# A change to a kernel

A Trainium2 kernel in Tile for eight cores. Each change is traced through the code before it is run; then its result is given, and at the end why.

## The inputs

From the reference program:

~~~python
D_MODEL = 1024
BATCH = 1
SEQ = 1024
DEPTH = 1
HEAD_DIM = 64
RET_HEADS = 8
DSA_HEADS = 8
RET_WIDTH = RET_HEADS * HEAD_DIM
DSA_WIDTH = DSA_HEADS * HEAD_DIM
MIX_WIDTH = RET_WIDTH + DSA_WIDTH
IDX_HEADS = 8
IDX_DIM = 64
TOPK_MAX = 256
RET_CHUNK = 128
Q_BLOCK = 128
D_FF = 2816
CONV_WIDTH = 3
ROPE_THETA = 10000.0
EPS = 1e-6
IN_SIZES = (RET_WIDTH, RET_WIDTH, RET_WIDTH, RET_WIDTH,
            DSA_WIDTH, HEAD_DIM, HEAD_DIM,
            IDX_HEADS * IDX_DIM, IDX_DIM, IDX_HEADS)
IN_WIDTH = 4 * RET_WIDTH + DSA_WIDTH + 2 * HEAD_DIM + IDX_HEADS * IDX_DIM + IDX_DIM + IDX_HEADS
kernel_name = "hymba_retention_dsa_convglu_sandwich"
_drawn_inputs = setup_float32
def setup_float32(seed: int = 0) -> dict:
    key = jax.random.key(0)
    ks = jax.random.split(key, 11)
    f32 = jnp.float32
    nrm = lambda k, shape, scale: jax.random.normal(k, shape, f32) * scale
    gain = lambda k: 1.0 + 0.02 * jax.random.normal(k, (DEPTH, D_MODEL), f32)
    return {
        "x": jax.random.normal(ks[0], (BATCH, SEQ, D_MODEL), f32),
        "mix_norm_pre": gain(ks[1]),
        "mix_norm_post": gain(ks[2]),
        "w_in": nrm(ks[3], (DEPTH, D_MODEL, IN_WIDTH), D_MODEL ** -0.5),
        "w_out": nrm(ks[4], (DEPTH, MIX_WIDTH, D_MODEL), MIX_WIDTH ** -0.5),
        "ffn_norm_pre": gain(ks[5]),
        "ffn_norm_post": gain(ks[6]),
        "w_up": nrm(ks[7], (DEPTH, D_MODEL, 2 * D_FF), D_MODEL ** -0.5),
        "conv_w": nrm(ks[8], (DEPTH, CONV_WIDTH, 2 * D_FF), CONV_WIDTH ** -0.5),
        "conv_b": nrm(ks[9], (DEPTH, 2 * D_FF), 0.01),
        "w_down": nrm(ks[10], (DEPTH, D_FF, D_MODEL), D_FF ** -0.5),
    }
def setup_float32(seed=0):
    import zlib
    import numpy as np
    out = dict(_drawn_inputs(seed))
    spreads = {}
    factors = {'mix_norm_post': 3.387, 'ffn_norm_pre': 3.242, 'ffn_norm_post': 4.76, 'conv_b': 6.842}
    for name, (base, spread) in spreads.items():
        noise = np.random.default_rng([zlib.crc32(name.encode()), seed]).standard_normal(out[name].shape)
        drawn = base * np.exp(spread * noise) if base else spread * noise
        out[name] = __import__('jax').numpy.asarray(drawn.astype(out[name].dtype))
    for name, factor in factors.items():
        out[name] = (out[name] * factor).astype(out[name].dtype)
    return out
def setup_inputs():
    return {k: jnp.asarray(v).astype(jnp.bfloat16) for k, v in setup_float32(0).items()}
~~~

## The kernel

This version passes the check below. Parts that the changes do not touch are left out, as marked.

~~~python
import contextlib
import numpy as np
import ml_dtypes
import concourse.bass as bass
from concourse import mybir
from concourse.replica_groups import PhysicalAddress, get_dma_mask_from_physical, logical_to_physical_core_id
BF = mybir.dt.bfloat16
F16 = mybir.dt.float16
F32 = mybir.dt.float32
ALU = mybir.AluOpType
ACT = mybir.ActivationFunctionType
PSUM = bass.MemoryType.PSUM
GROUP = [list(range(8))]
ROUNDS = 7
HALF = -512.0
NEG = -1e30
HIDDEN = -6e4
C_COS, C_SIN, C_POS, C_BRK, C_CAP, C_EI, C_GS, C_W = 0, 32, 64, 65, 67, 68, 84, 92
C_COC = C_W + 15 * ROUNDS
C_SIC, C_XI, C_KAP, C_COEF, C_END = C_COC + 32, C_COC + 64, C_COC + 72, C_COC + 80, C_COC + 112
UNITS = (((7, 0, 512, 0), (7, 512, 512, 512)), ((6, 0, 512, 0), (6, 512, 384, 512), (0, 0, 128, 896)),
         ((5, 0, 512, 0), (5, 512, 256, 512), (1, 0, 256, 768)), ((4, 0, 512, 0), (4, 512, 128, 512), (2, 0, 384, 640)),
         ((3, 0, 512, 0),))
SPANS = (((7, 0, 1024),), ((6, 0, 896), (0, 896, 128)), ((5, 0, 768), (1, 768, 256)), ((4, 0, 640), (2, 640, 384)), ((3, 0, 512),))
def input_shard_spec():
    return {"x": (None, ("core_a", "core_b", "hbm"), None)}
def _tables():
    inv = np.float32(10000.0) ** (-np.arange(0, 64, 2, dtype=np.float32) / np.float32(64))
    ang = np.arange(1024, dtype=np.float32)[:, None] * inv[None]
    lg = np.log(1.0 - 2.0 ** (-5.0 - np.arange(8, dtype=np.float64)))
    loc = np.arange(128, dtype=np.float64)
    p = np.arange(128)
    rows = np.zeros((1024, C_END), np.float32)
    for n in range(8):
        sl = slice(n * 128, (n + 1) * 128)
        t = 128 * (p // 16) + 16 * n + p % 16
        rows[sl, C_COS:C_COS + 32] = np.cos(ang[t])
        rows[sl, C_SIN:C_SIN + 32] = np.sin(ang[t])
        rows[sl, C_POS] = t
        rows[sl, C_BRK] = 1.0 / np.maximum(t + 1 - 255, 1.0)
        rows[sl, C_BRK + 1] = 1.0 / 256
        rows[sl, C_CAP] = np.where(t < 256, -5.5e4, 3e38)
        rows[sl, C_EI:C_EI + 16] = p[:, None] % 16 == np.arange(16)
        rows[sl, C_GS:C_GS + 8] = p[:, None] // 16 == np.arange(8)
        rows[sl, C_COC:C_COC + 32] = np.cos(ang[sl])
        rows[sl, C_SIC:C_SIC + 32] = np.sin(ang[sl])
        rows[sl, C_XI:C_XI + 8] = np.exp(lg[None] * (loc[:, None] + 1.0))
        rows[sl, C_KAP:C_KAP + 8] = np.exp(-lg[None] * (loc[:, None] + 1.0)) * 64 ** -0.5
        for m in range(n):
            for pr in range(4):
                for half in range(2):
                    c = np.exp(lg[2 * pr + half] * 128.0 * (n - m))
                    a = n * 128 + half * 64
                    rows[a:a + 64, C_COEF + m * 4 + pr] = c
    for r in range(ROUNDS):
        w = 4.0 ** -(r + 1)
        for s, (sign, i) in enumerate(((1, 1), (-1, 2), (1, 3))):
            c = C_W + (s * ROUNDS + r) * 5
            rows[:, c:c + 3] = sign * w
            rows[:, c + 3] = -sign * w * (0.75 * i if r + 2 < ROUNDS else 0.5)
            if r + 1 == ROUNDS:
                rows[:, c:c + 4] = 2 * w, 0, 0, -2 * w
    return rows
def root_of(arm):
    first = arm.logical - arm.logical % 8
    phys = logical_to_physical_core_id(first, arm.node_id_4)
    return PhysicalAddress.from_phys(phys, node_id=arm.node_id_4)
def eight(src, dst):
    mask, n = get_dma_mask_from_physical(src, dst), 0
    for b in range(16):
        if mask >> b & 1:
            n += 1
            if n > 8:
                mask &= ~(1 << b)
    return mask
def kernel(tc, ins, outs):
    nc = tc.nc
    out = outs[0]
    PE, V, A, G, S = nc.tensor, nc.vector, nc.scalar, nc.gpsimd, nc.sync
# ... lines 80 to 82 left out
    def after(inst, earlier, cls=mybir.DependencyClass.Sync):
        tc.add_manual_dep(inst.ins, earlier.ins.name,
                          mybir.DependencyInfo(cls, mybir.DependencyReason.DATA), reason="bulk loads in turn")
    bulk_q = []
    def bulk(o, i, behind=None):
        d = S.dma_start(out=o, in_=i)
        if len(bulk_q) >= 3:
            after(d, bulk_q[-3])
        if behind is not None:
            after(d, behind)
        bulk_q.append(d)
        return d
    ORD = {mybir.EngineType.PE, mybir.EngineType.Activation, mybir.EngineType.DVE, mybir.EngineType.SP, mybir.EngineType.Pool}
    with contextlib.ExitStack() as es:
        cst = es.enter_context(tc.tile_pool(name="cst", bufs=1))
        wk = es.enter_context(tc.tile_pool(name="wk", bufs=1))
        at_cm = tc.tile_pool(name="at", bufs=1)
        at = at_cm.__enter__()
        ps_cm = tc.tile_pool(name="ps", bufs=1, space=PSUM)
# ... lines 102 to 104 left out
        def big():
            return ps.tile([128, 1024], F32, name="big", tag="big", bufs=2)
        def sm(dt=F32):
            return ps.tile([128, 512] if dt == F32 else [128, 1024], dt, name="sm", tag="sm", bufs=4)
        A.preload_act_table_set("natural_log_exp_and_others")
        xc = at.tile([128, 1024], BF, name="xc")
        S.dma_start(out=xc[:], in_=ins["x"][0])
        xb = wk.tile([128, 1024], BF, name="xb")
# ... lines 113 to 120 left out
        gb = cst.tile([128, 4, 1024], BF, name="gb")
        A.dma_start(out=gb[:, 0], in_=ins["mix_norm_pre"][0:1, :].to_broadcast([128, 1024]))
        idh = cst.tile([128, 128], F16, name="idh")
        A.dma_start(out=idh[:], in_=idh_d[:, :])
        tab = cst.tile([128, C_END], F32, name="tab")
        S.dma_start(out=tab[:], in_=tab_d[bass.ds(pid * 128, 128), :])
        w_in = ins["w_in"][0].rearrange("(k p) c -> p k c", p=128)
        wi = wk.tile([128, 8, 3272], BF, name="wi", tag="wbig")
# ... lines 129 to 131 left out
        for c0 in (2688, 2944, 512):
            bulk(wi[:, :, c0:c0 + 256], w_in[:, :, c0:c0 + 256])
        eps6 = cst.tile([128, 3], F32, name="eps6")
# ... lines 135 to 137 left out
        fz = at.tile([128, 512], BF, name="fz")
        V.memset(fz[:], 0.0)
        iot = at.tile([128, 1024], F32, name="iot", tag="t4", bufs=3)
        G.iota(iot[:], [[1, 1024]], base=0, channel_multiplier=0, allow_small_or_imprecise_dtypes=True)
        iotp = at.tile([128, 128], F32, name="iotp")
        G.iota(iotp[:], [[1, 128]], base=0, channel_multiplier=-1, allow_small_or_imprecise_dtypes=True)
        def warm(n, lhs, rhs):
            f = sm()
            for _ in range(n):
                PE.matmul(f[:], lhs, rhs, start=True, stop=True)
        def rstd(ss, n, k, name):
            t = wk.tile([128, k], F32, name=name + "a")
            A.activation(t[:], ss, ACT.Ln, scale=1.0 / n, bias=eps6[:, 0:1])
            r = wk.tile([128, k], F32, name=name + "r")
            last = A.activation(r[:], t[:], ACT.Exp, scale=-0.5)
            return r, last
        def t4(src, k0):
            p = sm(F16)
            for k in range(4):
                PE.transpose(p[:, k * 128:(k + 1) * 128], src[:, (k0 + k) * 128:(k0 + k + 1) * 128], idh[:])
            return p[:, 0:512].rearrange("p (k r) -> p k r", k=4)
        warm(11, fz[:, 0:128], fz[:])
        junk = at.tile([128, 1024], BF, name="junk", tag="pr", bufs=2)
        ss0 = at.tile([128, 2], F32, name="ss0")
        A.activation(junk[:], xc[:], ACT.Square, accum_out=ss0[:, 0:1])
        xg = at.tile([128, 1024], F32, name="xg", tag="t4", bufs=3)
        V.tensor_tensor(xg[:], xc[:], gb[:, 0], ALU.mult)
        r0, _ = rstd(ss0[:, 0:1], 1024, 1, "r0")
        xs = at.tile([128, 1024], F16, name="xs", tag="t2b", bufs=2)
        hTc = at.tile([128, 8, 128], F16, name="hTc")
# ... lines 168 to 171 left out
        xg2 = at.tile([128, 1024], F32, name="xg2", tag="t4", bufs=3)
        G.tensor_tensor(xg2[:], xb[:], gb[:, 0], ALU.mult)
        A.activation(junk[:], xb[:], ACT.Square, accum_out=ss0[:, 1:2])
        r02, _ = rstd(ss0[:, 1:2], 1024, 1, "r02")
        xs2 = at.tile([128, 1024], F16, name="xs2", tag="t2b", bufs=2)
        hTs = at.tile([128, 8, 128], F16, name="hTs")
        warm(3, fz[:, 0:128], fz[:])
        def proj(dst, c0, n, h=None):
            h = hTs if h is None else h
            for k in range(8):
                PE.matmul(dst, h[:, k, :], wi[:, k, c0:c0 + n], start=(k == 0), stop=(k == 7))
        tabs = (tab[:, C_COS:C_COS + 32], tab[:, C_SIN:C_SIN + 32])
        tabc = (tab[:, C_COC:C_COC + 32], tab[:, C_SIC:C_SIC + 32])
        def rope_mul(E, src, H, name, tag, bufs, cs):
            t1 = at.tile([128, H, 2, 32], F32, name=name + "t1", tag=tag, bufs=bufs)
            t2 = at.tile([128, H, 2, 32], F32, name=name + "t2", tag=tag, bufs=bufs)
            for t, tb in ((t1, cs[0]), (t2, cs[1])):
                tb = tb.unsqueeze(1).unsqueeze(1) if len(tb.shape) == 2 else tb.unsqueeze(2)
                E.tensor_tensor(t[:], src, tb.to_broadcast([128, H, 2, 32]), ALU.mult)
            return t1[:], t2[:]
        def rope_add(E, dst, t12):
            t1, t2 = t12
            E.tensor_tensor(dst[:, :, 0:32], t1[:, :, 0], t2[:, :, 1], ALU.subtract)
            E.tensor_tensor(dst[:, :, 32:64], t1[:, :, 1], t2[:, :, 0], ALU.add)
        def halves(p):
            return p.rearrange("p (h t d) -> p h t d", t=2, d=32)
        def heads(p):
            return p[:, 0:512].rearrange("p (h d) -> p h d", h=8)
        wg = at.tile([128, 1152], F16, name="wg", tag="wg")
        G.memset(wg[:], 0.0)
        pk = sm()
# ... lines 203 to 206 left out
        ks2 = at.tile([128, 2, 64], F16, name="ks2")
        rope_add(V, ks2, rope_mul(V, halves(pk[:, 0:128]), 2, "kr", "t2k", 3, tabc))
        pay = at.tile([128, 192], F16, name="pay")
# ... lines 210 to 215 left out
        ev = at.tile([128, 8, 192], F16, name="ev")
        with tc.collective(replica_groups=GROUP, shared_outs=[ev[:]], sems=1) as cc:
            (recv,) = cc.sems
            inc = cc.remote_dma_broadcast_einops(ev[:], pay[:], remote_sem=recv, repeat="R p f -> S p R f")
            cc.wait_inc(recv, inc, acquire=[ev[:]])
        rtab = []
        for w, col in ((0, C_XI), (1, C_KAP)):
            cs = []
            for a in range(2):
                t = at.tile([128, 8, 32], F32, name=f"rtab{w}{a}")
# ... lines 226 to 229 left out
        rep = at.tile([128, 8, 8, 16], BF, name="rep")
        G.tensor_copy(rep[:], idh[:].rearrange("p (g i) -> p g i", g=8).unsqueeze(2).to_broadcast([128, 8, 8, 16]))
        for i, c0 in enumerate((768, 2048, 2304, 1024, 1280, 0, 256, 1536, 1792)):
            bulk(wi[:, :, c0:c0 + 256], w_in[:, :, c0:c0 + 256], behind=payw if i == 0 else None)
        wo = cst.tile([128, 8, 1024], BF, name="wo")
# ... lines 235 to 239 left out
        idb = cst.tile([128, 128], BF, name="idb")
        bulk(idb[:], idb_d[:, :])
        cA = cst.tile([88, 128], BF, name="cA")
        bulk(cA[0:44, :], ins["conv_b"][0].rearrange("(t p) -> t p", p=128))
        bulk(cA[44:88, :], ins["conv_w"][0, 2].rearrange("(t p) -> t p", p=128))
        cB = cst.tile([88, 128], BF, name="cB")
# ... lines 246 to 248 left out
        NCH = 11
        wus = [None] * NCH
        def load_up(ci, pool, behind=None):
            tgu = pool.tile([128, 2, 8, 256], BF, name=f"wu{ci}", tag=f"wu{ci}")
            for gu in range(2):
                c0 = 2816 * gu + ci * 256
                bulk(tgu[:, gu], w_up[:, :, c0:c0 + 256], behind=behind)
            wus[ci] = tgu
        NRES = 4
        for ci in range(NRES):
            load_up(ci, cst)
        def pe_t2(src, j0):
            p = sm(F16)
            for j in range(2):
                PE.transpose(p[:, j * 128:(j + 1) * 128], src[:, 2 * (j0 + j):2 * (j0 + j) + 2].rearrange("p a b -> p (a b)"), idh[:])
            return p[:, 0:256].rearrange("p (j r) -> p j r", j=2)
        def pe_t4(src):
            p = sm(F16)
            for j in range(4):
                PE.transpose(p[:, j * 128:(j + 1) * 128], src[:, 2 * j:2 * j + 2].rearrange("p a b -> p (a b)"), idh[:])
            return p[:, 0:512].rearrange("p (j r) -> p j r", j=4)
        piw = sm()
        proj(piw[:, 0:8], 3264, 8)
        iws = at.tile([128, 8], F32, name="iws")
        V.tensor_copy(iws[:], piw[:, 0:8])
        pq = []
# ... lines 275 to 277 left out
        maskb = at.tile([128, 1024], BF, name="maskb", tag="mb")
        wmx = at.tile([128, 1], F32, name="wmx")
# ... lines 280 to 283 left out
        ei = tab[:, C_EI:C_EI + 16].unsqueeze(1).to_broadcast([128, 8, 16])
        gs = at.tile([128, 8], F16, name="gs")
        V.tensor_copy(gs[:], tab[:, C_GS:C_GS + 8])
        lw = at.tile([128, 8, 16], F16, name="lw", tag="t1k", bufs=2)
        V.tensor_tensor(lw[:], ei, iws[:].unsqueeze(2).to_broadcast([128, 8, 16]), ALU.mult)
        iqs = at.tile([128, 8, 64], F16, name="iqs", tag="iqr")
        iqT = at.tile([128, 8, 8, 16], F16, name="iqT", tag="iqs0")
        def half_rope(c):
            rope_add(V, iqs[:, 4 * c:4 * c + 4], rope_mul(V, halves(pq[c][:, 0:256]), 4, f"qr{c}", "t1k", 2, tabs))
        def half_turn(c):
            p = sm(F16)
            for h in range(4):
                PE.transpose(p[0:64, h * 128:(h + 1) * 128], iqs[:, 4 * c + h], idh[:])
            (V.tensor_copy if c == 0 else A.copy)(iqT[0:64].rearrange("p g h i -> p h g i")[:, 4 * c:4 * c + 4],
                                                  p[0:64, 0:512].rearrange("p (h g i) -> p h g i", h=4, g=8))
        rqs = at.tile([128, 16, 64], F16, name="rqs")
        rv = at.tile([128, 8, 64], F16, name="rv")
        rg = at.tile([128, 512], F32, name="rg", tag="t2b", bufs=2)
        eg = at.tile([128, 512], F32, name="eg")
        spay = at.tile([128, 4, 64], BF, name="spay")
        sev = at.tile([128, 8, 4, 64], BF, name="sev")
        aqT = at.tile([128, 8, 8, 16], F16, name="aqT")
        rT = at.tile([128, 2, 4, 128], F16, name="rT")
        sc0 = at.tile([128, 8, 128], F16, name="sc0", tag="iqs0")
        rosr = at.tile([128, 8, 64], F16, name="rosr")
        of = at.tile([128, 8, 64], F32, name="of", tag="t2b", bufs=2)
        st = {}
        def project(c0, h=hTc):
            p = sm()
            proj(p[:], c0, 512, h)
            return p
        def side(w, p):
            rf = at.tile([128, 512], F32, name="rf", tag="rf", bufs=2)
            A.copy(rf[:], p[:])
            rope_add(G, rqs[:, 8 * w:8 * w + 8], rope_mul(G, halves(rf[:]), 8, f"rr{w}", "t2k", 3, rtab[w]))
        def make_dgc():
            dgc = at.tile([128, 28, 128], F16, name="dgc")
            for c in range(4):
                G.tensor_tensor(dgc[:, 7 * c:7 * c + 7], idh[:].unsqueeze(1).to_broadcast([128, 7, 128]),
                            tab[:, C_COEF + 7 * c:C_COEF + 7 * c + 7].unsqueeze(2).to_broadcast([128, 7, 128]), ALU.mult)
            return dgc
        def step_k():
            side(1, pkk)
            st["dgc"] = make_dgc()
        def step_v():
            A.copy(rv[:], heads(project(1024)))
        def step_q():
            side(0, project(0))
        def step_aq():
            p = project(2048, hTs)
            rf = at.tile([128, 512], F32, name="rf", tag="rf", bufs=2)
            A.copy(rf[:], p[:])
            rope_add(G, aqs, rope_mul(G, halves(rf[:]), 8, "ar", "t2k", 3, tabs))
        def step_aqT(c):
            p = sm(F16)
            for h in range(4):
                PE.transpose(p[64:128, h * 128:(h + 1) * 128], aqs[:, 4 * c + h], idh[:])
            A.copy(aqT[64:128].rearrange("p g h i -> p h g i")[:, 4 * c:4 * c + 4],
                   p[64:128, 0:512].rearrange("p (h g i) -> p h g i", h=4, g=8))
        def step_logits():
            st["lp"] = [logits(0), logits(1)]
        def step_g():
            st["pg"] = project(1536)
        def step_gcopy():
            p = st["pg"]
            A.copy(rg[:], p[:])
            A.activation(eg[:], p[:], ACT.Exp, scale=-1.0)
            G.tensor_scalar(eg[:], eg[:], 1e30, 1.0, ALU.min, ALU.add)
        def step_gate():
            A.activation(eg[:], eg[:], ACT.Ln)
            A.activation(eg[:], eg[:], ACT.Exp, scale=-1.0)
            G.tensor_tensor(eg[:], eg[:], rg[:], ALU.mult)
        def step_state():
            pst = sm()
            for j in range(4):
                PE.matmul(pst[:, j * 128:(j + 1) * 128], rqs[:, 8 + 2 * j:10 + 2 * j].rearrange("p a b -> p (a b)"),
                          rv[:, 2 * j:2 * j + 2].rearrange("p a b -> p (a b)"), start=True, stop=True)
            pst3 = pst[:, 0:512].rearrange("p (j d) -> p j d", j=4)
            A.copy(spay[0:64], pst3[0:64, :, 0:64])
            A.copy(spay[64:128], pst3[64:128, :, 64:128])
            with tc.collective(replica_groups=GROUP, shared_outs=[sev[:]], sems=1) as cc:
                (recv,) = cc.sems
                inc = cc.remote_dma_broadcast_einops(sev[:].rearrange("p r j d -> p r (j d)"), spay[:].rearrange("p j d -> p (j d)"),
                                                     remote_sem=recv, repeat="R p f -> S p R f")
                cc.wait_inc(recv, inc, acquire=[sev[:]])
        def step_kT():
            A.copy(rT[:, 1], pe_t4(rqs[:, 8:16]))
        def step_qT():
            A.copy(rT[:, 0], pe_t4(rqs[:, 0:8]))
        def step_scores(half):
            scr = sm()
            lo = 64 * half
            for j in range(4):
                PE.matmul(scr[:, j * 128:(j + 1) * 128], rT[lo:lo + 64, 1, j, :], rT[lo:lo + 64, 0, j, :], start=True, stop=True)
            hs = slice(4 * half, 4 * half + 4)
            V.tensor_tensor(sc0[:, hs], scr[:].rearrange("p (h c) -> p h c", h=4), c01[:].unsqueeze(1).to_broadcast([128, 4, 128]), ALU.mult)
        def step_prev():
            pp = sm()
            for j in range(4):
                for m in range(7):
                    PE.matmul(pp[:, j * 64:(j + 1) * 64], st["dgc"][:, m * 4 + j, :], sev[:, m, j, :], start=(m == 0), stop=(m == 6))
            pp3 = pp[:, 0:256].rearrange("p (j d) -> p j d", j=4)
            A.copy(prev[0:64, :, 0:64], pp3[0:64])
            A.copy(prev[64:128, :, 64:128], pp3[64:128])
        def step_out():
            po = sm()
            for j in range(4):
                PE.matmul(po[:, j * 128:(j + 1) * 128], rT[:, 0, j, :], prev[:, j, :], start=True, stop=False)
                for half in range(2):
                    h = 2 * j + half
                    PE.matmul(po[:, h * 64:(h + 1) * 64], sc0[:, half * 4 + j, :], rv[:, h, :], start=False, stop=(half == 1))
            A.copy(of[:], heads(po))
            o2 = at.tile([128, 8, 64], F32, name="o2", tag="t2k", bufs=3)
            A.activation(o2[:], heads(po), ACT.Square)
            G.tensor_tensor(of[:], of[:], eg[:].rearrange("p (h d) -> p h d", h=8), ALU.mult)
            st["o2"] = o2
        def step_norm():
            oss = at.tile([128, 8], F32, name="oss")
            V.tensor_reduce(oss[:], st["o2"][:], mybir.AxisListType.X, ALU.add)
            rr, _ = rstd(oss[:], 64, 8, "rr_")
            ros = at.tile([128, 8, 64], F16, name="ros", tag="iqr")
            G.tensor_tensor(ros[:], of[:], rr[:].unsqueeze(2).to_broadcast([128, 8, 64]), ALU.mult)
            with tc.collective(replica_groups=GROUP, shared_outs=[rosr[:]], sems=1) as cc:
                (recv,) = cc.sems
                inc = cc.remote_dma_broadcast_einops(rosr[:].rearrange("p h d -> p (h d)").rearrange_multi_partition("(r i) f -> r i f", r=8),
                                                     ros[:].rearrange("p h d -> p (h d)").rearrange_multi_partition("(s i) f -> s i f", s=8),
                                                     remote_sem=recv, rearrange="R S i f -> S R i f")
                cc.wait_inc(recv, inc, acquire=[rosr[:]])
        half_rope(0)
        pw = sm()
        PE.matmul(pw[:, 0:8], lw[:].rearrange("p h i -> p (h i)"), gs[:], start=True, stop=True)
        warm(6, fz[:, 0:128], fz[:])
        half_turn(0)
        half_rope(1)
        pkk = sm()
        proj(pkk[:, 0:512], 512, 512, hTc)
        half_turn(1)
        step_k()
        V.tensor_tensor(wg[:, 0:1152].rearrange("p (g s) -> p g s", s=144)[:, :, 0:16], ei,
                        pw[:, 0:8].unsqueeze(2).to_broadcast([128, 8, 16]), ALU.mult)
        c01 = cst.tile([128, 128], F16, name="c01")
        def masks():
            V.tensor_scalar(maskb[:], iot[:], tab[:, C_POS:C_POS + 1], HIDDEN, ALU.is_gt, ALU.mult)
            V.tensor_scalar(c01[:], iotp[:], 0.0, None, ALU.is_ge)
        CC = at.tile([128, ROUNDS, 5], F32, name="CC")
        G.memset(CC[:], 1.0)
        prev = at.tile([128, 4, 128], F16, name="prev")
        G.memset(prev[:], 0.0)
        scp = [big()[:, 0:512], big()[:, 0:512]]
        half_units = [tuple(sg for sg in u if (sg[3] < 512) == (half == 0)) for u in UNITS for half in range(2)]
        half_units = [u for u in half_units if u]
        last_of = {sg[1] // 512: (n, sg[0]) for n, u in enumerate(half_units) for sg in u}
        rls = {}
        def blocks(lo, c0, n):
            return ev[lo:lo + 64, c0 // 128:(c0 + n) // 128, 0:128]
        def score(u):
            sp = sm()
            for g, c0, n, off in half_units[u]:
                PE.matmul(sp[:, off % 512:off % 512 + n], iqT[0:64, g].rearrange("p h i -> p (h i)"), blocks(0, c0, n), start=True, stop=True)
            w = sum(sg[2] for sg in half_units[u])
            ra = at.tile([128, 512], F16, name="rl", tag="rl", bufs=6)
            if u % 2 == 0:
                A.activation(ra[:, 0:w], sp[:, 0:w], ACT.Relu, scale=0.125)
            else:
                V.tensor_scalar(ra[:, 0:w], sp[:, 0:w], 0.0, 0.125, ALU.max, ALU.mult)
            rls[u] = ra
        def weigh(u):
            for g, c0, n, off in half_units[u]:
                b, o = c0 // 512, c0 % 512
                PE.matmul(scp[b][:, o:o + n], wg[:, g * 128:(g + 1) * 128], rls[u][:, off % 512:off % 512 + n],
                          start=(g == 7), stop=(last_of[b] == (u, g)))
# ... lines 455 to 462 left out
        isc = at.tile([128, 1024], F16, name="isc")
        ssq = at.tile([128, 3], F32, name="ssq")
# ... lines 465 to 470 left out
        l2 = at.tile([128, 2], F32, name="l2")
        A.activation(l2[:], tab[:, C_BRK:C_BRK + 2], ACT.Ln, scale=ssq[:, 2:3], bias=eps6[:, 1:2])
        sq2 = at.tile([128, 2], F32, name="sq2")
        A.activation(sq2[:], l2[:], ACT.Exp, scale=0.5, bias=eps6[:, 2:3])
        aqs = at.tile([128, 8, 64], F16, name="aqs")
        w0 = at.tile([128, 1], F32, name="w0")
        V.tensor_tensor(w0[:], sq2[:, 0:1], sq2[:, 1:2], ALU.add)
        W = at.tile([128, 3, ROUNDS + 1, 5], F32, name="W")
# ... lines 479 to 482 left out
        junk2 = at.tile([128, 1024], BF, name="junk2", tag="pr", bufs=2)
        o3 = at.tile([128, 3, 5], F32, name="o3")
        mn = at.tile([128, 8], F32, name="mn")
        den = at.tile([128, 8], F32, name="den")
        rden = at.tile([128, 8], F32, name="rden")
        ats = at.tile([128, 8, 2, 64], F16, name="ats", tag="wg")
        selb = at.tile([128, 1024], BF, name="selb", tag="mb")
        def logits(u):
            lp = big()
            for g, c0, n, off in UNITS[u]:
                PE.matmul(lp[:, off:off + n], aqT[64:128, g].rearrange("p h i -> p (h i)"), blocks(64, c0, n), start=(off % 512 == 0), stop=False)
            return lp
        lms, prs, pTs = {}, {}, {}
        def masked(u, lp):
            for g, c0, n, off in UNITS[u]:
                PE.matmul(lp[:, off:off + n], rep[:, g].rearrange("p h i -> p (h i)"), selb[:, c0:c0 + n], start=False, stop=((off + n) % 512 == 0))
            lm = at.tile([128, 1024], F32, name="lm", tag="t4", bufs=3)
            for g, off, w in SPANS[u]:
                V.tensor_scalar(lm[:, off:off + w], lp[:, off:off + w], -0.125, 3e38, ALU.mult, ALU.min, accum_out=mn[:, g:g + 1])
            lms[u] = lm
        def expo(u):
            pr = at.tile([128, 1024], F16, name="pr", tag="pr", bufs=2)
            for g, off, w in SPANS[u]:
                A.activation(pr[:, off:off + w], lms[u][:, off:off + w], ACT.Exp, bias=mn[:, g:g + 1], scale=-1.0, accum_out=den[:, g:g + 1])
            prs[u] = pr
        def turn(u):
            n = sum(w for _, _, w in SPANS[u])
            pt = sm(F16)
            for b in range(0, n, 128):
                PE.transpose(pt[:, b:b + 128], prs[u][:, b:b + 128], idh[:])
            pT = at.tile([128, 1024], F16, name="pT", tag="pT", bufs=2)
            V.tensor_copy(pT[:, 0:n], pt[:, 0:n])
            pTs[u] = pT
        def values(u):
            if u == 0:
                st["pav"] = sm()
            for g, off, w in SPANS[u]:
                for b in range(w // 128):
                    PE.matmul(st["pav"][:, g * 64:(g + 1) * 64], pTs[u][:, off + b * 128:off + (b + 1) * 128], ev[:, b, 128:192],
                              start=(b == 0), stop=(b == w // 128 - 1))
        def scale_out(u):
            for g, _, _ in SPANS[u]:
                V.reciprocal(rden[:, g:g + 1], den[:, g:g + 1])
                V.tensor_scalar(ats[:, g], st["pav"][:, g * 64:(g + 1) * 64].unsqueeze(1).to_broadcast([128, 2, 64]), rden[:, g:g + 1], None, ALU.mult)
        def att_t(u):
            p = sm(F16)
            for n, (g, _, _) in enumerate(SPANS[u]):
                PE.transpose(p[:, n * 128:(n + 1) * 128], ats[:, g].rearrange("p t d -> p (t d)"), idh[:])
            for n, (g, _, _) in enumerate(SPANS[u]):
                q = p[:, n * 128:(n + 1) * 128].rearrange("p (j t i) -> p t j i", t=2, i=16)
                for par, E in ((0, V.tensor_copy), (1, A.copy)):
                    hp_ = slice(64 * par, 64 * par + 64)
                    E(attT[hp_, :, 16 * g:16 * g + 16], q[hp_, par])
        gaps = [(step_aq,), (step_v,), (step_state,), (step_q,), (lambda: step_aqT(0),), (lambda: step_aqT(1), step_g),
                (step_logits, step_gcopy, step_kT, step_qT)]
        def count(r, s):
            V.tensor_scalar(junk[:], isc[:], W[:, s, r, 4:5], -768.0, ALU.is_ge, ALU.add, accum_out=CC[:, r, s:s + 1])
# ... lines 540 to 549 left out
        thr = at.tile([128, 1], F32, name="thr")
        V.tensor_scalar(thr[:], W[:, 0, ROUNDS, 4:5], tab[:, C_CAP:C_CAP + 1], None, ALU.min)
        V.tensor_scalar(selb[:], isc[:], thr[:], NEG, ALU.is_lt, ALU.mult)
        retT = wk.tile([128, 4, 128], F16, name="retT")
        attT = wk.tile([128, 4, 128], F16, name="attT")
        def step_retT():
            V.tensor_copy(retT[:], pe_t4(rosr))
        def outp(ks):
            for k in ks:
                lh = retT[:, k, :] if k < 4 else attT[:, k - 4, :]
                for c in range(2):
                    PE.matmul(pm[c], lh, wo[:, k, c * 512:(c + 1) * 512], start=(k == 0), stop=(k == 7))
# ... lines 562 to 565 left out
        step_scores(1)
        step_gate()
        expo(1)
        steps = {0: (step_prev,), 1: (step_out,), 2: (step_norm,), 3: (), 4: ()}
        for u in range(5):
            turn(u)
            if u + 2 < 5:
                masked(u + 2, logits(u + 2))
            for step in steps[u]:
                step()
            if u + 2 < 5:
                expo(u + 2)
# ... lines 578 to 594 left out
        ff = es.enter_context(tc.tile_pool(name="ff", bufs=1, reuse_waits="tile"))
        wd = wk.tile([128, 22, 1024], BF, name="wd", tag="wbig")
        def load_dn(j0):
            bulk(wd[:, j0:j0 + 2], w_dn[:, j0:j0 + 2])
        for j0 in range(0, 14, 2):
            load_dn(j0)
        HALVES = (slice(0, 512), slice(512, 1024))
        junkf = ff.tile([128, 1024], BF, name="junkf")
        def row_sum(name, srcs):
            ss = ff.tile([128, 3], F32, name=name)
            for c in range(2):
                A.activation(junkf[:, HALVES[c]], srcs[c], ACT.Square, accum_out=ss[:, c:c + 1])
            return ss
        def total(ss):
            V.tensor_tensor(ss[:, 2:3], ss[:, 0:1], ss[:, 1:2], ALU.add)
            return ss[:, 2:3]
# ... lines 611 to 614 left out
        t1 = ff.tile([128, 1024], F32, name="t1", tag="f4", bufs=2)
# ... lines 616 to 618 left out
        r1, _ = rstd(tot1, 1024, 1, "r1")
        h1 = ff.tile([128, 1024], F32, name="h1")
        hg = ff.tile([128, 1024], F32, name="hg", tag="f4", bufs=2)
# ... lines 622 to 633 left out
        cv = cst.tile([128, 4, 44], F32, name="cv")
        A.copy(cv[:, 0:2], pc[:, 0:88].rearrange("p (a t) -> p a t", a=2))
        A.copy(cv[:, 2:4], pc[:, 128:216].rearrange("p (a t) -> p a t", a=2))
        hs = ff.tile([128, 1024], F16, name="hs")
        h2T = ff.tile([128, 8, 8, 18], F16, name="h2T")
        hp = ff.tile([128, 144], F16, name="hp")
# ... lines 640 to 648 left out
        hev = ff.tile([128, 8, 128], F16, name="hev")
# ... lines 650 to 664 left out
        pf_pool = es.enter_context(tc.tile_pool(name="pf", bufs=1, space=PSUM, reuse_waits="tile"))
        pf = [pf_pool.tile([128, 512], F32, name=f"pf{c}") for c in range(2)]
        pend = []
        LAG = 4
        def down(j, hh, c):
            PE.matmul(pf[c][:], hh[:], wd[:, j, HALVES[c]], start=(j == 0), stop=(j == 21))
        for j in range(22):
            w = wus[j // 2]
            jj = j % 2
            pu = pf_pool.tile([128, 512], F32, name="pu", tag="pu", bufs=6)
# ... lines 675 to 679 left out
            for gu in range(2):
# ... lines 681 to 683 left out
                y = ff.tile([128, 128], F32, name=f"y{gu}", tag=f"y{gu}", bufs=6)
# ... lines 685 to 689 left out
            sg = ff.tile([128, 128], F32, name="sg", tag="sg", bufs=4)
            silu = A.activation(sg[:], res[0][:], ACT.Silu)
            hh = ff.tile([128, 128], BF, name="hh", tag="hh", bufs=7)
# ... lines 693 to 706 left out
        t3 = ff.tile([128, 1024], F32, name="t3", tag="f4", bufs=2)
# ... lines 708 to 710 left out
        r3, _ = rstd(tot3, 1024, 1, "r3")
        PIECES = ((0, 384), (384, 640))
        obs, oevs = [], []
        for i, (c0, n) in enumerate(PIECES):
            oev = ff.tile([128, 8, n], BF, name=f"oev{i}", tag=f"wu{NRES + i}")
            G.memset(oev[:], 0.0)
            oevs.append(oev)
        for i, (c0, n) in enumerate(PIECES):
            ob = ff.tile([128, n], BF, name=f"ob{i}")
# ... lines 720 to 733 left out
        for i, (c0, n) in enumerate(PIECES):
# ... lines 735 to 739 left out
~~~

## The check

Each version is built for the chip and then run in the instruction-level simulator with its race detector on. The run must end, and the outputs must be finite and agree with the reference within bounds. A version can fail by a data race, a semaphore race, a deadlock, NaN or inf, wrong values, a read of memory that it has not written, or a refusal by the build. The simulator fills memory that was never written with NaN and refuses most reads of bytes that still belong to an earlier tile. Tile gives a tile its slot at its first write; tiles of one tag take their slots in the order in which the code first writes them, while other ready work may be reordered; a deadlock over slots is found when the kernel is built.

## Change 1, to the kernel above

~~~diff
--- before.py
+++ after.py
@@ -17,11 +17,12 @@
 HIDDEN = -6e4
 C_COS, C_SIN, C_POS, C_BRK, C_CAP, C_EI, C_GS, C_W = 0, 32, 64, 65, 67, 68, 84, 92
 C_COC = C_W + 15 * ROUNDS
-C_SIC, C_XI, C_KAP, C_COEF, C_END = C_COC + 32, C_COC + 64, C_COC + 72, C_COC + 80, C_COC + 112
-UNITS = (((7, 0, 512, 0), (7, 512, 512, 512)), ((6, 0, 512, 0), (6, 512, 384, 512), (0, 0, 128, 896)),
-         ((5, 0, 512, 0), (5, 512, 256, 512), (1, 0, 256, 768)), ((4, 0, 512, 0), (4, 512, 128, 512), (2, 0, 384, 640)),
+C_SIC, C_XI, C_KAP, C_UP, C_DN, C_MSK, C_END = C_COC + 32, C_COC + 64, C_COC + 72, C_COC + 80, C_COC + 84, C_COC + 88, C_COC + 95
+UNITS = (((7, 0, 512, 0), (7, 512, 512, 512)), ((0, 0, 128, 0), (6, 0, 384, 128), (6, 384, 512, 512)),
+         ((1, 0, 256, 0), (5, 0, 256, 256), (5, 256, 512, 512)), ((2, 0, 384, 0), (4, 0, 128, 384), (4, 128, 512, 512)),
          ((3, 0, 512, 0),))
-SPANS = (((7, 0, 1024),), ((6, 0, 896), (0, 896, 128)), ((5, 0, 768), (1, 768, 256)), ((4, 0, 640), (2, 640, 384)), ((3, 0, 512),))
+SPANS = (((7, 0, 1024),), ((0, 0, 128), (6, 128, 896)), ((1, 0, 256), (5, 256, 768)), ((2, 0, 384), (4, 384, 640)), ((3, 0, 512),))
+SLOT = {7: 0, 0: 1, 6: 2, 1: 3, 5: 4, 2: 5, 4: 6, 3: 7}
 def input_shard_spec():
     return {"x": (None, ("core_a", "core_b", "hbm"), None)}
 def _tables():
@@ -46,12 +47,12 @@
         rows[sl, C_SIC:C_SIC + 32] = np.sin(ang[sl])
         rows[sl, C_XI:C_XI + 8] = np.exp(lg[None] * (loc[:, None] + 1.0))
         rows[sl, C_KAP:C_KAP + 8] = np.exp(-lg[None] * (loc[:, None] + 1.0)) * 64 ** -0.5
-        for m in range(n):
-            for pr in range(4):
-                for half in range(2):
-                    c = np.exp(lg[2 * pr + half] * 128.0 * (n - m))
-                    a = n * 128 + half * 64
-                    rows[a:a + 64, C_COEF + m * 4 + pr] = c
+        for pr in range(4):
+            for half in range(2):
+                a = n * 128 + half * 64
+                rows[a:a + 64, C_UP + pr] = np.exp(-lg[2 * pr + half] * 128.0 * n)
+                rows[a:a + 64, C_DN + pr] = np.exp(lg[2 * pr + half] * 128.0 * n)
+        rows[sl, C_MSK:C_MSK + n] = 1.0
     for r in range(ROUNDS):
         w = 4.0 ** -(r + 1)
         for s, (sign, i) in enumerate(((1, 1), (-1, 2), (1, 3))):
@@ -129,7 +130,7 @@
         pida = A.partition_id()
         bulk(wi[:, :, 3200:3272], w_in[:, :, 3200:3272])
         bulk(wi[:, :, 2560:2688], w_in[:, :, 2560:2688])
-        for c0 in (2688, 2944, 512):
+        for c0 in (2688, 2944):
             bulk(wi[:, :, c0:c0 + 256], w_in[:, :, c0:c0 + 256])
         eps6 = cst.tile([128, 3], F32, name="eps6")
         V.memset(eps6[:, 0:1], 1e-6)
@@ -197,8 +198,10 @@
             return p.rearrange("p (h t d) -> p h t d", t=2, d=32)
         def heads(p):
             return p[:, 0:512].rearrange("p (h d) -> p h d", h=8)
+        iqT = at.tile([128, 8, 8, 16], F16, name="iqT", tag="iqs0")
         wg = at.tile([128, 1152], F16, name="wg", tag="wg")
         G.memset(wg[:], 0.0)
+        G.memset(iqT[64:128], 0.0)
         pk = sm()
         proj(pk[:, 0:64], 3200, 64, hTc)
         proj(pk[:, 64:192], 2560, 128, hTc)
@@ -229,7 +232,7 @@
             rtab.append(cs)
         rep = at.tile([128, 8, 8, 16], BF, name="rep")
         G.tensor_copy(rep[:], idh[:].rearrange("p (g i) -> p g i", g=8).unsqueeze(2).to_broadcast([128, 8, 8, 16]))
-        for i, c0 in enumerate((768, 2048, 2304, 1024, 1280, 0, 256, 1536, 1792)):
+        for i, c0 in enumerate((512, 768, 2048, 2304, 1024, 1280, 0, 256, 1536, 1792)):
             bulk(wi[:, :, c0:c0 + 256], w_in[:, :, c0:c0 + 256], behind=payw if i == 0 else None)
         wo = cst.tile([128, 8, 1024], BF, name="wo")
         w_out = ins["w_out"][0].rearrange("(k p) c -> p k c", p=128)
@@ -257,6 +260,15 @@
         NRES = 4
         for ci in range(NRES):
             load_up(ci, cst)
+        CC = at.tile([128, ROUNDS, 5], F32, name="CC")
+        G.memset(CC[:], 1.0)
+        prev = at.tile([128, 4, 128], F16, name="prev")
+        G.memset(prev[:], 0.0)
+        dgm = at.tile([128, 7, 128], F16, name="dgm")
+        G.tensor_tensor(dgm[:], idh[:].unsqueeze(1).to_broadcast([128, 7, 128]),
+                        tab[:, C_MSK:C_MSK + 7].unsqueeze(2).to_broadcast([128, 7, 128]), ALU.mult)
+        aqT = at.tile([128, 8, 8, 16], F16, name="aqT")
+        G.memset(aqT[0:64], 0.0)
         def pe_t2(src, j0):
             p = sm(F16)
             for j in range(2):
@@ -283,13 +295,10 @@
         V.tensor_scalar(iws[:], iws[:], wmx[:], None, ALU.mult)
         ei = tab[:, C_EI:C_EI + 16].unsqueeze(1).to_broadcast([128, 8, 16])
         gs = at.tile([128, 8], F16, name="gs")
-        V.tensor_copy(gs[:], tab[:, C_GS:C_GS + 8])
-        lw = at.tile([128, 8, 16], F16, name="lw", tag="t1k", bufs=2)
-        V.tensor_tensor(lw[:], ei, iws[:].unsqueeze(2).to_broadcast([128, 8, 16]), ALU.mult)
+        lw = at.tile([128, 8, 16], F16, name="lw", tag="t2k", bufs=3)
         iqs = at.tile([128, 8, 64], F16, name="iqs", tag="iqr")
-        iqT = at.tile([128, 8, 8, 16], F16, name="iqT", tag="iqs0")
         def half_rope(c):
-            rope_add(V, iqs[:, 4 * c:4 * c + 4], rope_mul(V, halves(pq[c][:, 0:256]), 4, f"qr{c}", "t1k", 2, tabs))
+            rope_add(V, iqs[:, 4 * c:4 * c + 4], rope_mul(V, halves(pq[c][:, 0:256]), 4, f"qr{c}", "t1k", 4, tabs))
         def half_turn(c):
             p = sm(F16)
             for h in range(4):
@@ -302,7 +311,6 @@
         eg = at.tile([128, 512], F32, name="eg")
         spay = at.tile([128, 4, 64], BF, name="spay")
         sev = at.tile([128, 8, 4, 64], BF, name="sev")
-        aqT = at.tile([128, 8, 8, 16], F16, name="aqT")
         rT = at.tile([128, 2, 4, 128], F16, name="rT")
         sc0 = at.tile([128, 8, 128], F16, name="sc0", tag="iqs0")
         rosr = at.tile([128, 8, 64], F16, name="rosr")
@@ -316,15 +324,9 @@
             rf = at.tile([128, 512], F32, name="rf", tag="rf", bufs=2)
             A.copy(rf[:], p[:])
             rope_add(G, rqs[:, 8 * w:8 * w + 8], rope_mul(G, halves(rf[:]), 8, f"rr{w}", "t2k", 3, rtab[w]))
-        def make_dgc():
-            dgc = at.tile([128, 28, 128], F16, name="dgc")
-            for c in range(4):
-                G.tensor_tensor(dgc[:, 7 * c:7 * c + 7], idh[:].unsqueeze(1).to_broadcast([128, 7, 128]),
-                            tab[:, C_COEF + 7 * c:C_COEF + 7 * c + 7].unsqueeze(2).to_broadcast([128, 7, 128]), ALU.mult)
-            return dgc
         def step_k():
+            pkk = project(512)
             side(1, pkk)
-            st["dgc"] = make_dgc()
         def step_v():
             A.copy(rv[:], heads(project(1024)))
         def step_q():
@@ -359,8 +361,9 @@
                 PE.matmul(pst[:, j * 128:(j + 1) * 128], rqs[:, 8 + 2 * j:10 + 2 * j].rearrange("p a b -> p (a b)"),
                           rv[:, 2 * j:2 * j + 2].rearrange("p a b -> p (a b)"), start=True, stop=True)
             pst3 = pst[:, 0:512].rearrange("p (j d) -> p j d", j=4)
-            A.copy(spay[0:64], pst3[0:64, :, 0:64])
-            A.copy(spay[64:128], pst3[64:128, :, 64:128])
+            for half in range(2):
+                q = slice(64 * half, 64 * half + 64)
+                V.tensor_tensor(spay[q], pst3[q, :, q], tab[q, C_UP:C_UP + 4].unsqueeze(2).to_broadcast([64, 4, 64]), ALU.mult)
             with tc.collective(replica_groups=GROUP, shared_outs=[sev[:]], sems=1) as cc:
                 (recv,) = cc.sems
                 inc = cc.remote_dma_broadcast_einops(sev[:].rearrange("p r j d -> p r (j d)"), spay[:].rearrange("p j d -> p (j d)"),
@@ -379,12 +382,12 @@
             V.tensor_tensor(sc0[:, hs], scr[:].rearrange("p (h c) -> p h c", h=4), c01[:].unsqueeze(1).to_broadcast([128, 4, 128]), ALU.mult)
         def step_prev():
             pp = sm()
-            for j in range(4):
-                for m in range(7):
-                    PE.matmul(pp[:, j * 64:(j + 1) * 64], st["dgc"][:, m * 4 + j, :], sev[:, m, j, :], start=(m == 0), stop=(m == 6))
+            for m in range(7):
+                PE.matmul(pp[:, 0:256], dgm[:, m], sev[:, m].rearrange("p j d -> p (j d)"), start=(m == 0), stop=(m == 6))
             pp3 = pp[:, 0:256].rearrange("p (j d) -> p j d", j=4)
-            A.copy(prev[0:64, :, 0:64], pp3[0:64])
-            A.copy(prev[64:128, :, 64:128], pp3[64:128])
+            for half in range(2):
+                q = slice(64 * half, 64 * half + 64)
+                V.tensor_tensor(prev[q, :, q], pp3[q], tab[q, C_DN:C_DN + 4].unsqueeze(2).to_broadcast([64, 4, 64]), ALU.mult)
         def step_out():
             po = sm()
             for j in range(4):
@@ -409,37 +412,39 @@
                                                      ros[:].rearrange("p h d -> p (h d)").rearrange_multi_partition("(s i) f -> s i f", s=8),
                                                      remote_sem=recv, rearrange="R S i f -> S R i f")
                 cc.wait_inc(recv, inc, acquire=[rosr[:]])
+        warm(2, fz[:, 0:128], fz[:])
         half_rope(0)
+        half_rope(1)
+        half_turn(0)
+        warm(2, fz[:, 0:128], fz[:])
+        half_turn(1)
+        V.tensor_copy(gs[:], tab[:, C_GS:C_GS + 8])
+        V.tensor_tensor(lw[:], ei, iws[:].unsqueeze(2).to_broadcast([128, 8, 16]), ALU.mult)
         pw = sm()
         PE.matmul(pw[:, 0:8], lw[:].rearrange("p h i -> p (h i)"), gs[:], start=True, stop=True)
-        warm(6, fz[:, 0:128], fz[:])
-        half_turn(0)
-        half_rope(1)
-        pkk = sm()
-        proj(pkk[:, 0:512], 512, 512, hTc)
-        half_turn(1)
-        step_k()
+        warm(4, fz[:, 0:128], fz[:])
         V.tensor_tensor(wg[:, 0:1152].rearrange("p (g s) -> p g s", s=144)[:, :, 0:16], ei,
                         pw[:, 0:8].unsqueeze(2).to_broadcast([128, 8, 16]), ALU.mult)
         c01 = cst.tile([128, 128], F16, name="c01")
         def masks():
             V.tensor_scalar(maskb[:], iot[:], tab[:, C_POS:C_POS + 1], HIDDEN, ALU.is_gt, ALU.mult)
             V.tensor_scalar(c01[:], iotp[:], 0.0, None, ALU.is_ge)
-        CC = at.tile([128, ROUNDS, 5], F32, name="CC")
-        G.memset(CC[:], 1.0)
-        prev = at.tile([128, 4, 128], F16, name="prev")
-        G.memset(prev[:], 0.0)
         scp = [big()[:, 0:512], big()[:, 0:512]]
         half_units = [tuple(sg for sg in u if (sg[3] < 512) == (half == 0)) for u in UNITS for half in range(2)]
         half_units = [u for u in half_units if u]
-        last_of = {sg[1] // 512: (n, sg[0]) for n, u in enumerate(half_units) for sg in u}
+        pieces = []
+        for n, u in enumerate(half_units):
+            for g, c0, k, off in u:
+                cuts = [c0] + [512] * (c0 < 512 < c0 + k) + [c0 + k]
+                pieces += [(n, g, a, b - a, off % 512 + a - c0) for a, b in zip(cuts, cuts[1:])]
+        last_of = {a // 512: (n, g) for n, g, a, k, off in pieces}
         rls = {}
-        def blocks(lo, c0, n):
-            return ev[lo:lo + 64, c0 // 128:(c0 + n) // 128, 0:128]
+        def blocks(c0, n):
+            return ev[:, c0 // 128:(c0 + n) // 128, 0:128]
         def score(u):
             sp = sm()
             for g, c0, n, off in half_units[u]:
-                PE.matmul(sp[:, off % 512:off % 512 + n], iqT[0:64, g].rearrange("p h i -> p (h i)"), blocks(0, c0, n), start=True, stop=True)
+                PE.matmul(sp[:, off % 512:off % 512 + n], iqT[:, g].rearrange("p h i -> p (h i)"), blocks(c0, n), start=True, stop=True)
             w = sum(sg[2] for sg in half_units[u])
             ra = at.tile([128, 512], F16, name="rl", tag="rl", bufs=6)
             if u % 2 == 0:
@@ -448,10 +453,11 @@
                 V.tensor_scalar(ra[:, 0:w], sp[:, 0:w], 0.0, 0.125, ALU.max, ALU.mult)
             rls[u] = ra
         def weigh(u):
-            for g, c0, n, off in half_units[u]:
-                b, o = c0 // 512, c0 % 512
-                PE.matmul(scp[b][:, o:o + n], wg[:, g * 128:(g + 1) * 128], rls[u][:, off % 512:off % 512 + n],
-                          start=(g == 7), stop=(last_of[b] == (u, g)))
+            for n, g, c0, k, off in pieces:
+                if n == u:
+                    b, o = c0 // 512, c0 % 512
+                    PE.matmul(scp[b][:, o:o + k], wg[:, g * 128:(g + 1) * 128], rls[u][:, off:off + k],
+                              start=(g == 7), stop=(last_of[b] == (u, g)))
         for u in range(len(half_units)):
             score(u)
             if u == 3:
@@ -485,12 +491,12 @@
         mn = at.tile([128, 8], F32, name="mn")
         den = at.tile([128, 8], F32, name="den")
         rden = at.tile([128, 8], F32, name="rden")
-        ats = at.tile([128, 8, 2, 64], F16, name="ats", tag="wg")
+        ats = at.tile([128, 8, 64], F16, name="ats", tag="wg")
         selb = at.tile([128, 1024], BF, name="selb", tag="mb")
         def logits(u):
             lp = big()
             for g, c0, n, off in UNITS[u]:
-                PE.matmul(lp[:, off:off + n], aqT[64:128, g].rearrange("p h i -> p (h i)"), blocks(64, c0, n), start=(off % 512 == 0), stop=False)
+                PE.matmul(lp[:, off:off + n], aqT[:, g].rearrange("p h i -> p (h i)"), blocks(c0, n), start=(off % 512 == 0), stop=False)
             return lp
         lms, prs, pTs = {}, {}, {}
         def masked(u, lp):
@@ -498,12 +504,12 @@
                 PE.matmul(lp[:, off:off + n], rep[:, g].rearrange("p h i -> p (h i)"), selb[:, c0:c0 + n], start=False, stop=((off + n) % 512 == 0))
             lm = at.tile([128, 1024], F32, name="lm", tag="t4", bufs=3)
             for g, off, w in SPANS[u]:
-                V.tensor_scalar(lm[:, off:off + w], lp[:, off:off + w], -0.125, 3e38, ALU.mult, ALU.min, accum_out=mn[:, g:g + 1])
+                V.tensor_scalar(lm[:, off:off + w], lp[:, off:off + w], -0.125, 3e38, ALU.mult, ALU.min, accum_out=mn[:, SLOT[g]:SLOT[g] + 1])
             lms[u] = lm
         def expo(u):
             pr = at.tile([128, 1024], F16, name="pr", tag="pr", bufs=2)
             for g, off, w in SPANS[u]:
-                A.activation(pr[:, off:off + w], lms[u][:, off:off + w], ACT.Exp, bias=mn[:, g:g + 1], scale=-1.0, accum_out=den[:, g:g + 1])
+                A.activation(pr[:, off:off + w], lms[u][:, off:off + w], ACT.Exp, bias=mn[:, SLOT[g]:SLOT[g] + 1], scale=-1.0, accum_out=den[:, SLOT[g]:SLOT[g] + 1])
             prs[u] = pr
         def turn(u):
             n = sum(w for _, _, w in SPANS[u])
@@ -518,25 +524,31 @@
                 st["pav"] = sm()
             for g, off, w in SPANS[u]:
                 for b in range(w // 128):
-                    PE.matmul(st["pav"][:, g * 64:(g + 1) * 64], pTs[u][:, off + b * 128:off + (b + 1) * 128], ev[:, b, 128:192],
+                    PE.matmul(st["pav"][:, SLOT[g] * 64:(SLOT[g] + 1) * 64], pTs[u][:, off + b * 128:off + (b + 1) * 128], ev[:, b, 128:192],
                               start=(b == 0), stop=(b == w // 128 - 1))
         def scale_out(u):
-            for g, _, _ in SPANS[u]:
-                V.reciprocal(rden[:, g:g + 1], den[:, g:g + 1])
-                V.tensor_scalar(ats[:, g], st["pav"][:, g * 64:(g + 1) * 64].unsqueeze(1).to_broadcast([128, 2, 64]), rden[:, g:g + 1], None, ALU.mult)
+            a = SLOT[SPANS[u][0][0]]
+            b = a + len(SPANS[u])
+            V.reciprocal(rden[:, a:b], den[:, a:b])
+            V.tensor_tensor(ats[:, a:b], st["pav"][:, a * 64:b * 64].rearrange("p (n d) -> p n d", d=64),
+                            rden[:, a:b].unsqueeze(2).to_broadcast([128, b - a, 64]), ALU.mult)
         def att_t(u):
             p = sm(F16)
-            for n, (g, _, _) in enumerate(SPANS[u]):
-                PE.transpose(p[:, n * 128:(n + 1) * 128], ats[:, g].rearrange("p t d -> p (t d)"), idh[:])
-            for n, (g, _, _) in enumerate(SPANS[u]):
-                q = p[:, n * 128:(n + 1) * 128].rearrange("p (j t i) -> p t j i", t=2, i=16)
-                for par, E in ((0, V.tensor_copy), (1, A.copy)):
-                    hp_ = slice(64 * par, 64 * par + 64)
-                    E(attT[hp_, :, 16 * g:16 * g + 16], q[hp_, par])
-        gaps = [(step_aq,), (step_v,), (step_state,), (step_q,), (lambda: step_aqT(0),), (lambda: step_aqT(1), step_g),
-                (step_logits, step_gcopy, step_kT, step_qT)]
+            gs_ = [g for g, _, _ in SPANS[u]]
+            for n, g in enumerate(gs_):
+                for par in range(2):
+                    PE.transpose(p[64 * par:64 * par + 64, n * 128:(n + 1) * 128], ats[:, SLOT[g]], idh[:])
+            a4 = attT[:].rearrange("p j (g i) -> p j g i", i=16)
+            step = gs_[-1] - gs_[0] if len(gs_) > 1 else 1
+            for par in range(2):
+                q = slice(64 * par, 64 * par + 64)
+                A.copy(a4[q, :, gs_[0]:gs_[-1] + 1:step],
+                       p[q, 0:128 * len(gs_)].rearrange("p (g j t i) -> p t j g i", t=2, i=16, j=4)[:, par])
+        gaps = [(step_aq,), (step_v,), (step_state,), (step_q,), (lambda: step_aqT(0),), (lambda: step_aqT(1), step_g, lambda: warm(6, idh[:], hTc[:, 0:4])),
+                (step_logits, step_gcopy, step_kT, step_qT, step_prev)]
+        junk3 = at.tile([128, 1024], BF, name="junk3", tag="wg")
         def count(r, s):
-            V.tensor_scalar(junk[:], isc[:], W[:, s, r, 4:5], -768.0, ALU.is_ge, ALU.add, accum_out=CC[:, r, s:s + 1])
+            V.tensor_scalar((junk3 if s else junk)[:], isc[:], W[:, s, r, 4:5], -768.0, ALU.is_ge, ALU.add, accum_out=CC[:, r, s:s + 1])
         for r in range(ROUNDS):
             quad = r + 1 < ROUNDS
             count(r, 0)
@@ -563,18 +575,17 @@
         expo(0)
         masked(1, st["lp"][1])
         step_scores(0)
+        expo(1)
         step_scores(1)
-        step_gate()
-        expo(1)
-        steps = {0: (step_prev,), 1: (step_out,), 2: (step_norm,), 3: (), 4: ()}
+        steps = {0: (step_out,), 1: (step_gate,), 2: (step_norm,), 3: (), 4: ()}
         for u in range(5):
+            if u + 2 < 5:
+                masked(u + 2, logits(u + 2))
             turn(u)
             if u + 2 < 5:
-                masked(u + 2, logits(u + 2))
+                expo(u + 2)
             for step in steps[u]:
                 step()
-            if u + 2 < 5:
-                expo(u + 2)
             if u:
                 values(u - 1)
                 scale_out(u - 1)
~~~

### Trace

1. The diff, hunk by hunk.
- Constants: `C_COEF` goes; `C_UP`, `C_DN`, `C_MSK` come; `C_END` shrinks by 17 columns. `UNITS` and `SPANS` are reordered; `SLOT` is new.
- `_tables`: the pair coefficients become up, down and mask columns.
- Loads: `wi` columns 512:768 move into the later list.
- `iqT` (tag `iqs0`) moves up, with a memset of rows 64:128.
- `CC`, `prev` and `aqT` move up; `dgm` replaces `dgc`; rows 0:64 of `aqT` are cleared.
- `lw` moves from tag `t1k` to `t2k`; `t1k` gets 4 slots.
- `step_k` now projects for itself and builds no `dgc`.
- `step_state` and `step_prev` scale on VectorE.
- Main sequence: half ropes and turns are reordered; the `pkk` lines and `step_k()` go.
- `pieces`, `blocks`, `score`, `weigh`, `logits` cover full partitions and cut at 512.
- `ats` becomes `[128, 8, 64]`; `scale_out`, `att_t`, `gaps` are rewritten; `junk3` takes tag `wg`.
- Tail: `expo`, `step_gate`, `step_prev` move.

2. Tables. `C_MSK = C_COC + 84 + 4 = C_COC + 88`, seven columns, so `C_END = C_COC + 95`. Core n sets `C_MSK:C_MSK + n`, at most 7. For head 0, lg is about -0.0317, and n = 7 gives an up factor of exp(28.4), about 2e12, held in bf16 `spay`. Does the large factor overflow? No: `dgm` zeroes m >= n by a finite product, and `C_DN` undoes the rest. The exponent range of bf16 covers it.

3. The cut units. Unit 1 is `(0,0,128,0), (6,0,384,128), (6,384,512,512)`. The second half crosses key 512: `cuts` = [384, 512, 896], giving (6, 384, 128, off 0) and (6, 512, 384, off 128). Each `weigh` matmul stays inside one 512-column `scp` bank. Group 7 is first in both halves and carries `start`. For unit 3, (4,128,512,512) is cut into 384 and 128. The last unit is (3,0,512,0), uncut. `last_of` takes the last piece of each half. Closed.

4. Do the full-partition matmuls meet unwritten rows? `score` reads `iqT[:, g]`: rows 0:64 come from `half_turn`, rows 64:128 from `G.memset(iqT[64:128], 0.0)`. `logits` reads `aqT[:, g]`: rows 64:128 from `step_aqT`, rows 0:64 from `G.memset(aqT[0:64], 0.0)`. The moving operand `ev` is filled by the broadcast, so zero times finite is zero. In `logits`, the segment at off 128 has no start; the Trainium skill's PSUM page says a clear bit makes such a matmul overwrite, and the off 0 segment cleared the bank's bits. Closed.

5. Tags. `wg` now serves `wg`, `junk3`, `ats` in first-write order: `wg` is last read in `weigh`, `junk3` is written in `count(r, s)` with s above 0, and `ats` is written in `scale_out`, after the counts. `wg` takes 2304 bytes, `junk3` 2048, `ats` 1024. `iqs0` goes from `iqT` to `sc0`, whose first write is in `step_scores`, after the scoring. `lw` takes 256 bytes of a 2048-byte `t2k` slot and is freed by the `pw` matmul. `t1k` holds the four half-rope temporaries. No cycle appears in these.

6. `att_t`. Two transposes of `ats[:, SLOT[g]]`, [128, 64], go to rows 0:64 and 64:128 of `p`. Slices: [0, 6] gives 0:7:6, which is 0 and 6; [1, 5] gives 1:6:4; [2, 4] gives 2:5:2; single spans use step 1. `(g j t i)` is 4·2·16 = 128 per group. `SLOT` makes a pair adjacent: unit 1 uses 1:3, unit 4 uses 7:8. The new VectorE multiply has one PSUM tensor and one SBUF tensor, which is legal. Closed.

7. `step_state` and `step_prev` on VectorE: `spay[q]` with q = 64:128 reads `pst3[q, :, q]`, the second head's diagonal block, and `tab[q, ...]` on the same partitions. `step_prev` writes `prev[q, :, q]`, whose off-diagonal blocks the memset cleared. `step_prev` now sits in the last gap, after `step_state` sent `sev` in gap 2. Closed.

8. The removed block. It was `pkk = sm()`, `proj(pkk[:, 0:512], 512, 512, hTc)`, `half_turn(1)`, `step_k()`. `half_turn(1)` returns above. `step_k` is redefined as `pkk = project(512)`, `side(1, pkk)`. Who calls it after the change? The new `gaps` hold `step_aq`; `step_v`; `step_state`; `step_q`; `step_aqT(0)`; `step_aqT(1)`, `step_g`, a warm; `step_logits`, `step_gcopy`, `step_kT`, `step_qT`, `step_prev`. The tail has `step_scores` twice and `steps` with `step_out`, `step_gate`, `step_norm`. No added line contains a call to `step_k`.

9. Could an omitted line call it? Those lines are the same before and after: the offset is +6 from the `weigh` hunk to 485/491, and +12 from the `gaps` hunk to 563/575. An omitted call would have run `step_k` a second time in the passing version, reprojecting nothing and rewriting the same `rqs` half. That is improbable but not excluded by the print. On the printed lines, the call is gone.

10. What that leaves. `side(1, ...)` is the only printed writer of `rqs[:, 8:16]`, through `rqs[:, 8 * w:8 * w + 8]` with w = 1. `step_q` writes `rqs[:, 0:8]` only. In gap 2, `step_state` runs `PE.matmul(pst[...], rqs[:, 8 + 2 * j:10 + 2 * j]..., rv...)`; for j = 0 it reads heads 8 and 9, for j = 3 heads 14 and 15. None of those bytes has a writer, and even `rqs` itself gets its first write only in gap 3. `step_kT` reads the same half in gap 6. The read has no writer on any schedule.

11. Weighing. Units, slots, zeroed rows and transposes close. The missing `step_k()` leaves the retention keys unwritten, and the first reader is the state matmul. That precedes any NaN reaching an output, and needs no race. The forecast is a refused read of memory never written; NaN spreading from there is the second possibility, and the doubt left is an omitted second call.

Verdict before the run: it reads memory that it has not written, or goes out of bounds (chance of passing: 10 in 100).

### Result

The version read memory that it had not written, or went out of bounds.

~~~text
concourse.bass_interp.WorkerFailure: Worker process crashed during simulation: 1 (exit code 1), 2 (exit code 1), 3 (exit code 1), 4 (exit code 1), 5 (exit code 1), 6 (exit code 1), 7 (exit code 1), 8 (exit code 1)
Worker 1 raised RuntimeError: Attempt to read data for sbuf tensor rqs_339 (id: 58) accessed memory that's uninitialized
(The other workers' errors are in this exception's `raised`, and on stderr.)
~~~

## Trying a fix

Steps 8 and 10 found it: `rqs_339` is `rqs`, whose half 8:16 `step_state` reads unwritten. Gap 0 can supply `step_k`, ahead of that read and after `rtab`. The tail has the same slip: `step_out` now reads `eg` before `step_gate` finishes it.

~~~diff
--- before.py
+++ after.py
@@ -545,5 +545,5 @@
                 A.copy(a4[q, :, gs_[0]:gs_[-1] + 1:step],
                        p[q, 0:128 * len(gs_)].rearrange("p (g j t i) -> p t j g i", t=2, i=16, j=4)[:, par])
-        gaps = [(step_aq,), (step_v,), (step_state,), (step_q,), (lambda: step_aqT(0),), (lambda: step_aqT(1), step_g, lambda: warm(6, idh[:], hTc[:, 0:4])),
+        gaps = [(step_k, step_aq), (step_v,), (step_state,), (step_q,), (lambda: step_aqT(0),), (lambda: step_aqT(1), step_g, lambda: warm(6, idh[:], hTc[:, 0:4])),
                 (step_logits, step_gcopy, step_kT, step_qT, step_prev)]
         junk3 = at.tile([128, 1024], BF, name="junk3", tag="wg")
@@ -578,5 +578,5 @@
         expo(1)
         step_scores(1)
-        steps = {0: (step_out,), 1: (step_gate,), 2: (step_norm,), 3: (), 4: ()}
+        steps = {0: (step_gate, step_out), 1: (), 2: (step_norm,), 3: (), 4: ()}
         for u in range(5):
             if u + 2 < 5:
~~~

`step_k` writes heads 8:16 before `step_state` and `step_kT`. Its `sm`, `rf` and `t2k` tiles die inside the step, so no slot cycle is expected. With the old order, `of` would be multiplied by 1 + exp(-g) instead of the gate, giving wrong values; `step_gate` first restores g / (1 + exp(-g)). No space is added. The left-out loop over `gaps` and another hidden fault remain the doubts. Chance of passing: 83 in 100.

The patched version passed the check.

The run confirms that `step_k` in gap 0 writes the keys before their first reader, as the forecast had hoped of the left-out loop over `gaps`. The patch cures the printed faults, though the version was not run on a chip. The slip in the tail is not the same as the first: there the producer is not missing but stands after its reader. No run tested the `step_gate` hunk alone; the code's arithmetic carries it. It gives up the change's later place for `step_gate`, at u = 1 after `step_out`.

## Why change 1 failed

The check's own rule decides the case: a matmul such as the state matmul may not read bytes that were never written. Before the change, `step_k()` ran directly in the main sequence, ahead of all the gaps; the change deleted that call and put no other in its place.

The second fault turns on another rule: a value updated in place means what the last write in program order made of it. Waits keep that order and cannot mend it. Before the change, `step_gate()` stood before the loop that ran `step_out`. No run showed this fault alone.

A chip would be harmed too: the code gives the state matmul, and later the score matmul, whatever bytes lay in that SBUF, so retention would be built on keys never computed. Such a chip run was not run.

The trace in hindsight. The forecast was right. Steps 8 and 10 decided it: no printed caller of `step_k`, then the reader without a writer. Step 9 rested on left-out lines; the result settles that doubt, since a hidden call before `step_state` would have written the heads.

The trace lists the move of `step_gate` in step 1 but never follows it, and so misses a second fault: in the failing version `step_out` uses `eg` at u = 0, and the gate is formed only at u = 1. The patched version runs `step_gate` just before `step_out` at u = 0; the reported read does not depend on it.

Step 2's "about 2e12" is the right order: exp(0.03175 · 128 · 7) = exp(28.45), about 2.3e12.

To carry over. When a change turns an inline producer into a step function and deletes its direct call, look for a surviving call ahead of the first reader, and check which slice each remaining writer covers. When it moves a step that updates a tile in place, check that each reader still comes on the right side of the update.
